# A change to a kernel

A Trainium2 kernel in raw Bass. Each change is traced through the code before it is run; then its result is given, and at the end why.

## The inputs

From the reference program:

~~~python
D_MODEL = 1024
BATCH = 1
SEQ = 512
DEPTH = 1
GLA_HEADS = 4
GLA_KEY_DIM = D_MODEL // 2
GLA_VALUE_DIM = D_MODEL
GLA_HEAD_K = GLA_KEY_DIM // GLA_HEADS
GLA_HEAD_V = GLA_VALUE_DIM // GLA_HEADS
GATE_RANK = 16
GATE_NORMALIZER = 16.0
CHUNK = 64
POOL_GROUPS = 4
POOL_WIDTH = D_MODEL // 2
POOL_GROUP_W = POOL_WIDTH // POOL_GROUPS
POOL_OUT_GROUP_W = D_MODEL // POOL_GROUPS
POOL_WINDOWS = (2, 4, 8, 16)
N_BRANCHES = 2
D_FF = -(-8 * D_MODEL // (3 * 256)) * 256
IN_WIDTH = 2 * GLA_KEY_DIM + 2 * GLA_VALUE_DIM + 2 * GATE_RANK + POOL_WIDTH + N_BRANCHES * D_MODEL
EPS = 1e-6
ATTN_HEADS = 8
ATTN_HEAD_DIM = 64
ATTN_WIDTH = ATTN_HEADS * ATTN_HEAD_DIM
DILATED_PATTERNS = ((128, 1), (512, 4), (2048, 16))
ATTN_BLOCK = 128
N_BUCKETS = 32
MAX_DISTANCE = 2048
NEG_INF = -1e30
HGRN_HEADS = 8
HGRN_KEY_DIM = 128
HGRN_VAL_DIM = 128
HGRN_FDIM = HGRN_HEADS * HGRN_KEY_DIM
HGRN_WIDTH = HGRN_HEADS * HGRN_VAL_DIM
HGRN_CHUNK = 64
_drawn_inputs = setup_inputs
def setup_inputs(seed=0):
    out = dict(first_inputs(seed))
    for name, value in second_inputs(seed + 1).items():
        if name != "x":
            out[name + "_2"] = value
    return out
def setup_inputs(seed=0):
    import zlib
    import numpy as np
    out = dict(_drawn_inputs(seed))
    spreads = {}
    factors = {'b_decay_fwd': 5.754,
     'b_decay_bwd': 5.541,
     'gla_norm': 3.584,
     'b_ada_2': 3.353,
     'norm_g_2': 2.896,
     'hgrn_onorm_g_2': 4.064,
     'hgrn_lb_2': 5.58}
    for name, (base, spread) in spreads.items():
        noise = np.random.default_rng([zlib.crc32(name.encode()), seed]).standard_normal(out[name].shape)
        drawn = base * np.exp(spread * noise) if base else spread * noise
        out[name] = __import__('jax').numpy.asarray(drawn.astype(out[name].dtype))
    for name, factor in factors.items():
        out[name] = (out[name] * factor).astype(out[name].dtype)
    return out
~~~

## The kernel

This version passes the check below. Parts that the changes do not touch are left out, as marked.

~~~python
import concourse.bass as bass
from concourse import mybir
from contextlib import ExitStack
import numpy as np
P = 128
DM = 1024
L = 512
KT = DM // P
TT = L // P
GLA_HEADS, DK, DV, CHUNK = 4, 128, 256, 64
NCH = L // CHUNK
RANK = 16
POOL_WINDOWS = (2, 4, 8, 16)
NG = len(POOL_WINDOWS)
PAD = 8
# ... lines 16 to 21 stand in the diff
PATTERNS = ((128, 1), (512, 4), (2048, 16))
NEG_INF = -1e30
EPS = 1e-6
LEVELS = 7
BW = 640
# ... lines 27 to 36 left out
U_LR, U_HEAD, U_C, U_POOL, U_BR, U_OUT = 0, 1, 17, 23, 24, 28
U_FIN, U_FOUT, U_ATT, U_HG, U_G2 = 32, 54, 70, 78, 94
U_BA, U_BB, U_OUT2, U_END = 102, 104, 108, 112
def first_tile(u):
# ... lines 41 to 46 left out
    if u <= U_ATT:
# ... lines 48 to 53 left out
def shape_constants():
    f = np.float32
    ident = np.eye(P, dtype=f)
# ... lines 57 to 82 left out
def build(nc, inp, out):
# ... lines 84 to 88 left out
    def at(name, kb, shape, dt=f32):
        return nc.alloc_sbuf_tensor_at(name, shape, dt, offset=BASE + int(kb * KB))
    raw = at("raw", 0, [P, 2, 16 * P])
    whi = at("whi", 16, [P, 2, 16 * P], f32r)
    wlo = at("wlo", 32, [P, 2, 16 * P], f32r)
    hhi = at("hhi", 48, [P, KT, L], f32r)
    hlo = at("hlo", 64, [P, KT, L], f32r)
# ... lines 96 to 98 left out
    ident = at("ident", S0, [P, P])
# ... lines 100 to 111 left out
    amax = at("amax", S0 + 3.75, [P, 2, TT])
    xss, xrs = amax[:, 0, :], amax[:, 1, :]
    aden = at("aden", S0 + 4, [P, 2, TT])
    dec = at("dec", S0 + 4.25, [P, 2, NCH])
    relb = at("relb", S0 + 4.375, [P, A_HEADS])
    tick = at("tick", S0 + 3.4375, [1, 8])
    A0 = 101.5
# ... lines 119 to 159 left out
    oa = at("oa", A0, [P, AW // P, L])
    ob = at("ob", A0 + 8, [P, KT, L])
    sga = at("sga", A0 + 24, [P, KT, L])
    sgb = at("sgb", A0 + 40, [P, KT, L])
    aq, ak = at("aq", A0 + 56, [P, L]), at("ak", A0 + 58, [P, L])
    av, az = at("av", A0 + 60, [P, L]), at("az", A0 + 62, [P, L])
# ... lines 166 to 172 stand in the diff
    hw = at("hw", A0 + 68, [P, LEVELS, L])
    hqe, hkd = at("hqe", A0 + 82, [P, L]), at("hkd", A0 + 84, [P, L])
    hkT = at("hkT", A0 + 86, [P, TT, P])
    hit = at("hit", A0 + 88, [P, TT, P])
    hsc = at("hsc", A0 + 90, [P, TT, P])
# ... lines 178 to 186 left out
    bias_dram = nc.dram_tensor("bias_scratch", (A_HEADS, BW), f32, kind="Internal").ap()
    ctx = ExitStack()
    with ctx:
        acc = [ctx.enter_context(nc.psum_tensor(f"acc{b}", [P, L], f32)) for b in range(4)]
        M = [ctx.enter_context(nc.psum_tensor(f"mid{b}", [P, L], f32)) for b in range(4)]
        def sem(name):
            return ctx.enter_context(nc.semaphore(name))
        s_acc_free = [sem(f"acc_free{b}") for b in range(4)]
        s_unit_in = [sem(f"unit_in{b}") for b in range(2)]
        s_ada_in = [sem(f"ada_in{b}") for b in range(2)]
        s_a_out = sem("a_out")
        s_a_tr = sem("a_tr")
        s_acc_full = sem("acc_full")
# ... lines 200 to 217 left out
        s_aexp = sem("aexp")
        s_amax = sem("amax")
        s_aprob = sem("aprob")
        s_apt = sem("apt")
        s_apv = sem("apv")
        s_arec = sem("arec")
        s_av_tr = sem("av_tr")
        s_avt = sem("avt")
# ... lines 226 to 284 left out
        s_logit = sem("logit")
# ... lines 286 to 320 left out
        s_score = sem("score")
        s_silu_c = sem("silu_c")
        s_unit_hi = sem("unit_hi")
        s_unit_lo = sem("unit_lo")
# ... lines 325 to 339 left out
        s_y_tr = sem("y_tr")
        def later(n):
            return not isinstance(n, int) or n > 0
        def nth(n):
# ... lines 344 to 349 stand in the diff
            return t[:, ds(k, 1)] if not isinstance(k, int) else t[:, k:k + 1]
        def vtile(v):
            return v.rearrange("p (a b) -> p a b", b=P)
        def used_before(u, lin=None):
# ... lines 354 to 356 left out
        def split_hi(act, u, slot, n=16 * P, lin=None):
            act.wait_ge(s_unit_in[slot], unit_count(u, slot))
            if later(used_before(u, lin)):
                act.wait_ge(s_acc_full, used_before(u, lin))
            nc.scalar.activation(whi[:, slot, 0:n], raw[:, slot, 0:n], ACT.Copy).then_inc(s_unit_hi, 1)
        def split_lo(pool, u, slot, n=16 * P):
            pool.wait_ge(s_unit_hi, u + 1)
            nc.gpsimd.tensor_tensor(wlo[:, slot, 0:n], raw[:, slot, 0:n], whi[:, slot, 0:n].bitcast(f32),
                                    ALU.subtract).then_inc(s_unit_lo, 1)
        def unit_count(u, slot):
            return 32 * (u // 2 + 1) if isinstance(u, int) else (u - slot) * 16 + 32
        def raw_free(sp, u):
            if later(u - 1):
                sp.wait_ge(s_unit_lo, u - 1)
        def pe_tile(bank, slot, j, nk, ncol, xh, xl):
            for k in range(nk):
                h = whi[:, slot, k * ncol + j * P:k * ncol + (j + 1) * P]
                lo = wlo[:, slot, k * ncol + j * P:k * ncol + (j + 1) * P]
                nc.tensor.matmul(acc[bank][:, :], h, xh[:, k, :], start=(k == 0), stop=False)
# ... lines 376 to 381 stand in the diff
                for k in range(KT):
                    h, lo = whi[:, slot, k * DV:(k + 1) * DV], wlo[:, slot, k * DV:(k + 1) * DV]
                    xs = slice(t * P, (t + 1) * P)
                    nc.tensor.matmul(o, xh[:, k, xs], h, start=(k == 0), stop=False)
                    nc.tensor.matmul(o, xh[:, k, xs], lo, start=False, stop=False)
                    last = nc.tensor.matmul(o, xl[:, k, xs], h, start=False, stop=(k == KT - 1))
            last.then_inc(s_acc_full, 1)
        def kview(w, c0, n):
            return w.rearrange("(k p) n -> p k n", p=P)[:, :, ds(c0, n)]
        def rawk(slot, nk, ncol, j0=0, n=None):
            return raw[:, slot, 0:nk * ncol].rearrange("p (k n) -> p k n", k=nk)[:, :, j0:j0 + (n or ncol)]
        def TL(u0, c, per=0, i=0):
            t = first_tile(u0) + c
            if isinstance(i, int):
                t += per * i
                return t % 4, t + 1, t // 4
            return t % 4, t + 1 + i * per, t // 4 + i * (per // 4)
        def moved(u0, c, per=0, i=0):
            b, _, free = TL(u0, c, per, i)
            return s_acc_free[b], free + 1
        w_in, w_in2 = inp["w_in"][0], inp["w_in_2"][0]
        w_fin, w_fout = inp["w_ffn_in"][0], inp["w_ffn_out"][0]
        def bias_load(eng, i):
            eng.dma_start(abias[:, :, :], bass.AP(tensor=bias_dram.tensor, offset=i * (2 * BW),
                                                  ap=[[1, P], [BW, 2], [1, L]])).then_inc(s_bias_in, 32)
# ... lines 407 to 417 left out
        def _(sp):
            def load(u, slot, src, nk=KT, ncol=2 * P):
                raw_free(sp, u)
                sp.dma_start(rawk(slot, nk, ncol), src).then_inc(s_unit_in[slot], 32)
            def load_pair(u, slot, w, ca, cb):
                raw_free(sp, u)
                sp.dma_start(rawk(slot, KT, 2 * P, 0, P), kview(w, ca, P)).then_inc(s_unit_in[slot], 16)
                sp.dma_start(rawk(slot, KT, 2 * P, P, P), kview(w, cb, P)).then_inc(s_unit_in[slot], 16)
            xn = inp["x"][0].rearrange("(t p) d -> t p d", p=P)
            sp.dma_start(ident[:, :], inp["ident"]).then_inc(s_id_in, 16)
# ... lines 428 to 509 left out
        def _(act):
            A = nc.scalar.activation
            LN_EXP = "natural_log_exp_and_others"
# ... lines 513 to 535 left out
            for t in range(TT):
# ... lines 537 to 539 left out
                A(nsq[:, :, :].rearrange("p a n -> p (a n)"), xnat[:, t, :], ACT.Square,
                  accum_out=xss[:, t:t + 1]).then_inc(s_x_rms, 1)
# ... lines 542 to 555 left out
            b, full, _ = TL(U_LR, 0)
# ... lines 557 to 583 left out
            def head_evict_qk(h):
                for c, dst, sc in ((0, gq, DK ** -0.5), (1, gk, 1.0)):
                    b, full, _ = TL(U_HEAD, c, 8, h)
# ... lines 587 to 590 left out
            def head_evict_ga(h):
                for c in range(2):
                    b, full, _ = TL(U_HEAD, 2 + c, 8, h)
                    act.wait_ge(s_acc_full, full)
                    A(cols(sig_ga, h * 2 + c), acc[b][:, :], ACT.Sigmoid).then_inc(s_acc_free[b], 1)
            def head_evict_v(h):
                for c in range(2):
                    b, full, _ = TL(U_HEAD, 4 + c, 8, h)
# ... lines 599 to 602 left out
            def head_evict_r(h):
                for c in range(2):
                    b, full, _ = TL(U_HEAD, 6 + c, 8, h)
# ... lines 606 to 660 left out
            for j in range(2):
                split_hi(act, U_C + j + 1, (U_C + j + 1) % 2)
                for c in range(2):
                    b, full, _ = TL(U_C, 2 * j + c)
# ... lines 665 to 669 left out
            for j in range(4):
# ... lines 671 to 680 left out
                for c in range(2):
                    b, full, _ = TL(U_C, 4 + 2 * j + c)
# ... lines 683 to 690 left out
            for j in range(4):
                split_hi(act, U_BR + j + 1, (U_BR + j + 1) % 2)
                for c in range(2):
                    k = 2 * j + c
                    act.wait_ge(s_merged, k + 1)
                    A(mhi[:, k, :], sig_ga[:, k, :], ACT.Copy).then_inc(s_merge_hi, 1)
            act.wait_ge(s_merge_lo, KT)
            for j in range(4):
                for k in (2 * j, 2 * j + 1):
                    act.wait_ge(s_x_tr, k + 1)
                    A(xres[:, k, :], M[k % 4][:, :], ACT.Copy).then_inc(s_x_res, 1)
                split_hi(act, U_OUT + j + 1, (U_OUT + j + 1) % 2)
                for k in (2 * j, 2 * j + 1):
                    act.wait_ge(*moved(U_OUT, k))
# ... lines 705 to 708 left out
            def ffn_tile(i, j):
                b, full, _ = TL(U_FIN, 2 * j, 4, i)
                act.wait_ge(s_acc_full, full)
                A(fsg[:, j, :], acc[b][:, :], ACT.Sigmoid).then_inc(s_f_sig, 1)
                bu, _, free = TL(U_FIN, 2 * j + 1, 4, i)
                act.wait_ge(s_acc_free[bu], free + 1)
                A(cols(ahi, i * 2 + j), faa[:, j, :], ACT.Copy).then_inc(s_f_hi, 1)
# ... lines 716 to 724 left out
            with act.Fori(0, 4) as i:
                for j in range(4):
                    v = U_FOUT + 1 + j
                    split_hi(act, v + i * 4, v % 2, FT // 2 * P if j < 3 else 16 * P, lin=first_tile(v - 1) + i * 4)
                    if j % 2:
                        k = i * 2 + j // 2
                        act.wait_ge(*moved(U_FOUT, j, 4, i))
                        act.wait_ge(s_norm_acc, k + nth(1))
                        A(fsg[:, 0, :], cols(xres, k), ACT.Square).then_inc(s_norm_sq, 1)
                        act.wait_ge(s_mid_acc, k + 1)
                        A(fsg[:, 1, :], cols(xres, k), ACT.Square, scale=col(vcol, k + R_NFIN)).then_inc(s_mid_sq, 1)
            def att_split(i, j):
                v = U_ATT + 1 + j
                split_hi(act, v + i * 2, v % 2, lin=first_tile(v - 1) + i * 4)
            nc.scalar.preload_act_table_set(LN_EXP)
            act.wait_ge(s_eps, 2)
            act.wait_ge(s_mid_sum, 1)
            A(nsq[:, 1, :], M[1][:, :], ACT.Ln, bias=eps2_col[:, :]).then_inc(s_mid_step, 1)
            act.wait_ge(s_mid_step, 2)
            A(nsq[:, 1, :], nsq[:, 1, :], ACT.Exp, scale=-0.5).then_inc(s_mid_step, 1)
            norm_rs(1)
            act.wait_ge(s_mod, 3)
            norm_hi(1, att_split, shift=True)
            def att_copy(i, c, dst, scale=1.0):
                b, full, _ = TL(U_ATT, c, 4, i)
                act.wait_ge(s_acc_full, full)
                A(dst[:, :], acc[b][:, :], ACT.Copy, scale=scale).then_inc(s_acc_free[b], 1)
            def att_evict0(i, first=False):
                if later(i):
                    act.wait_ge(s_score, i * 8)
                att_copy(i, 0, aq, AE ** -0.5)
                att_copy(i, 1, ak)
            def att_evict1(i):
                if later(i):
                    act.wait_ge(s_av_tr, i)
                att_copy(i, 2, av)
                b, full, _ = TL(U_ATT, 3, 4, i)
                act.wait_ge(s_acc_full, full)
                if later(i):
                    act.wait_ge(s_a_out, i + 1)
# ... lines 765 to 806 stand in the diff
            def hg_evict_f(h):
                b, full, _ = TL(U_HG, 1, 4, h)
                act.wait_ge(s_acc_full, full)
                if later(h):
                    act.wait_ge(s_h_b, h)
                A(hf[:, :], acc[b][:, :], ACT.Sigmoid).then_inc(s_acc_free[b], 1)
            def hg_evict_q(h):
                b, full, _ = TL(U_HG, 0, 4, h)
                act.wait_ge(s_acc_full, full)
                if later(h):
                    act.wait_ge(s_h_op, h * 2)
                    act.wait_ge(s_h_w, h * 7)
                    act.wait_ge(s_h_score, h * 8 - 7)
                A(hq[:, :], acc[b][:, :], ACT.Sigmoid).then_inc(s_hq_sig, 1)
# ... lines 821 to 832 stand in the diff
                act.wait_ge(s_h_fg, g * 2 + 2)
                A(hf[:, :], hf[:, :], ACT.Ln).then_inc(s_h_ln, 1)
                act.wait_ge(s_h_df, g * 8 + 1)
                A(hkd[:, :], hkd[:, :], ACT.Exp).then_inc(s_h_ex, 1)
                act.wait_ge(s_h_b, g + 1)
                A(dec[:, 0, 0:TT], hb[:, :].rearrange("p (n c) -> p n c", c=P)[:, :, P - 1], ACT.Exp)\
                    .then_inc(s_h_ex, 1)
                for lev in range(LEVELS):
                    act.wait_ge(s_h_df, g * 8 + 2 + lev)
                    A(hw[:, lev, :], hw[:, lev, :], ACT.Exp).then_inc(s_h_lex, 1)
            def hg_query(g):
                if later(g):
                    act.wait_ge(s_h_o, g)
                A(hqe[:, :], hb[:, :], ACT.Exp).then_inc(s_h_ex, 1)
            def hg_copies(g):
                act.wait_ge(s_h_itr, g + 1)
                A(hit[:, :, :].rearrange("p t v -> p (t v)"), M[0][:, :], ACT.Copy).then_inc(s_h_cp, 1)
                act.wait_ge(s_h_ktr, g + 1)
                A(hkT[:, :, :].rearrange("p t k -> p (t k)"), M[1][:, :], ACT.Copy).then_inc(s_h_cp, 1)
            def hg_square(g):
                act.wait_ge(s_h_o, g + 1)
                A(hsq[:, :], M[2][:, :], ACT.Square).then_inc(s_h_sq, 1)
            def hg_rs(g):
                act.wait_ge(s_h_sum, g + 1)
# ... lines 857 to 867 stand in the diff
                A((sga if k < KT else sgb)[:, k % KT, :], acc[b][:, :], ACT.Sigmoid).then_inc(s_acc_free[b], 1)
            def hg_iteration(g, last=False):
                hg_factors(g)
                hg_evict_i(g)
                if later(g):
# ... lines 873 to 875 left out
                else:
                    hg_split(g + 1, 0)
                if later(g):
# ... lines 879 to 888 left out
                else:
                    hg_split(g + 1, 1)
# ... lines 891 to 894 left out
            with act.Fori(1, H_HEADS - 1) as g:
# ... lines 896 to 898 left out
            for j in range(2, 8):
# ... lines 900 to 904 left out
                if j == 5:
                    act.wait_ge(s_h_out, H_HEADS + 1)
                    for k in range(AW // P):
                        A(oahi[:, k, :], oa[:, k, :], ACT.Copy).then_inc(s_oa_hi, 1)
            for k in range(KT):
                A(hhi[:, k, :], ob[:, k, :], ACT.Copy).then_inc(s_ob_hi, 1)
            for u in range(U_BA, U_OUT2):
                split_hi(act, u + 1, (u + 1) % 2)
                if u >= U_BB:
                    for c in range(2):
                        k = 2 * (u - U_BB) + c
                        act.wait_ge(s_merge2, k + 1)
                        A(nhi[:, k, :], sgb[:, k, :], ACT.Copy).then_inc(s_n_hi, 1)
            def out_tile(k):
                act.wait_ge(*moved(U_OUT2, k))
                norm_square(2, k)
                A(yT[:, k, :], xres[:, k, :], ACT.Copy, scale=vcol[:, R_FG + k:R_FG + k + 1]).then_inc(s_yT, 1)
# ... lines 922 to 927 left out
            nc.scalar.preload_act_table_set(LN_EXP)
            act.wait_ge(s_norm_sum, 3)
            A(xss, M[3][:, 0:TT], ACT.Ln, bias=eps_col[:, :]).then_inc(s_norm_ln, 1)
            act.wait_ge(s_norm_ln, 3)
            A(xrs, xss, ACT.Exp, scale=-0.5).then_inc(s_norm_rs, 1)
            act.wait_ge(s_norm_rs, 3)
            act.wait_ge(s_y_nat, KT)
            for t in (2, 3):
                A(ynat[:, t, :], ynat[:, t, :], ACT.Copy, scale=xrs[:, t:t + 1]).then_inc(s_y_act, 1)
# ... lines 937 to 944 stand in the diff
            V.memset(eps2_col[:, :], EPS * EPS).then_inc(s_eps, 1)
            V.memset(one_col[:, :], 1.0).then_inc(s_means, 1)
            for t, width in ((mean_dm, DM), (mean_dv, DV), (mean_p, P)):
                V.memset(t[:, :], 1.0 / width).then_inc(s_means, 1)
# ... lines 949 to 953 left out
            def norm_add(n, k):
# ... lines 955 to 959 left out
                V.tensor_tensor(nacc[:, :], nacc[:, :], nsq[:, k % 2, :], ALU.add).then_inc(s_norm_acc, 1)
            def norm_split(n, g, rs=nrs, shift=False):
                def low(k):
                    dve.wait_ge(s_norm_hi, nth(n + 1) + k + 1)
                    h = hhi[:, k, :].bitcast(f32)
                    if shift:
                        V.scalar_tensor_tensor(hlo[:, k, :], nht[:, k % 2, :], mod[:, k:k + 1], h, ALU.add,
                                               ALU.subtract).then_inc(s_norm_lo, 1)
                    else:
                        V.tensor_tensor(hlo[:, k, :], nht[:, k % 2, :], h, ALU.subtract).then_inc(s_norm_lo, 1)
# ... lines 970 to 981 left out
            for k in range(KT):
                dve.wait_ge(s_norm_hi, k + 1)
                V.scalar_tensor_tensor(hlo[:, k, :], x_bank(k)[:, :], vcol[:, R_NM + k:R_NM + k + 1],
                                       hhi[:, k, :].bitcast(f32), ALU.mult, ALU.subtract).then_inc(s_norm_lo, 1)
            dve.wait_ge(s_vcol, 1)
            for i in range(8):
                dve.wait_ge(s_la_abs, i + 1)
                V.tensor_scalar(lt[:, 1, i % 2, :], M[i % 4][:, :], vcol[:, R_BF + i:R_BF + i + 1], 0.0,
                                ALU.add, ALU.min).then_inc(s_la_min, 1)
# ... lines 991 to 997 left out
                V.tensor_tensor_scan(o, rst[:, :], a, 0.0, ALU.mult, ALU.add).then_inc(s_b_ready, 1)
# ... lines 999 to 1007 left out
            V.tensor_tensor(lbt[:, 5, :], lbt[:, 3, :], lbt[:, 4, :], ALU.add).then_inc(s_lb, 1)
            dve.wait_ge(s_lb, 5)
            V.reciprocal(lbt[:, 5, :], lbt[:, 5, :]).then_inc(s_lb, 1)
# ... lines 1011 to 1013 left out
            V.tensor_scalar(lbt[:, 1, :], lbt[:, 0, :], -1.0, 1.0, ALU.mult, ALU.add).then_inc(s_lb, 1)
            def gla_derive(h):
                dve.wait_ge(*moved(U_HEAD, 0, 8, h))
# ... lines 1017 to 1032 left out
            def head_r(h):
                for c in range(2):
                    b, _, _ = TL(U_HEAD, 6 + c, 8, h)
# ... lines 1036 to 1063 left out
            def gla_final(g):
# ... lines 1065 to 1068 left out
                for j in range(2):
                    b, _, free = TL(U_HEAD, 6 + j, 8, g)
# ... lines 1071 to 1127 left out
            for k in range(KT):
                b, full, free = TL(U_POOL, k)
# ... lines 1130 to 1136 left out
            for k in range(KT):
                b, full, free = TL(U_BR, k)
# ... lines 1139 to 1147 left out
            for k in range(KT):
                b, full, free = TL(U_OUT, k)
# ... lines 1150 to 1155 left out
            def ada_tile(n, slot):
                w = ada[:, slot, :, :]
                dve.wait_ge(s_ada_in[slot], (n - slot) * 8 + 16)
# ... lines 1159 to 1161 left out
                V.tensor_tensor(w[:, 0:4, :], w[:, 0:4, :], w[:, 4:8, :], ALU.add).then_inc(s_ada_step, 1)
                dve.wait_ge(s_ada_step, n * 3 + 2)
                V.tensor_tensor(w[:, 0:2, :], w[:, 0:2, :], w[:, 2:4, :], ALU.add).then_inc(s_ada_step, 1)
                dve.wait_ge(s_ada_step, n * 3 + 3)
                V.tensor_tensor(w[:, 0, :], w[:, 0, :], w[:, 1, :], ALU.add).then_inc(s_ada_sum, 1)
            dve.wait_ge(s_silu_c, 1)
            with dve.Fori(0, FT // 2) as i:
                for j in range(2):
                    ada_tile(i * 2 + j, j)
                    bg, _, gfree = TL(U_FIN, 2 * j, 4, i)
                    bu, full, ufree = TL(U_FIN, 2 * j + 1, 4, i)
                    dve.wait_ge(s_f_sig, i * 2 + j + 1)
                    V.tensor_tensor(fsg[:, j, :], fsg[:, j, :], acc[bg][:, :], ALU.mult)\
                        .then_inc(s_acc_free[bg], 1)
                    dve.wait_ge(s_acc_full, full)
                    dve.wait_ge(s_acc_free[bg], gfree + 1)
                    V.tensor_tensor(faa[:, j, :], fsg[:, j, :], acc[bu][:, :], ALU.mult)\
                        .then_inc(s_acc_free[bu], 1)
# ... lines 1180 to 1186 left out
            def ffn_out(i):
                for j in range(4):
                    b, full, _ = TL(U_FOUT, j, 4, i)
                    dve.wait_ge(s_acc_full, full)
                    if j:
                        dve.wait_ge(s_acc_free[(b - 1) % 4], TL(U_FOUT, j - 1, 4, i)[2] + 1)
                    x = cols(xres, i * 2 + j // 2)
                    V.tensor_tensor(x, x, acc[b][:, :], ALU.add).then_inc(s_acc_free[b], 1)
                    if j % 2:
# ... lines 1196 to 1198 left out
                        V.tensor_tensor(faa[:, 0, :], faa[:, 0, :], fsg[:, 0, :], ALU.add).then_inc(s_norm_acc, 1)
                        dve.wait_ge(s_mid_sq, k + 1)
                        dve.wait_ge(s_mid_acc, k + 1)
                        V.tensor_tensor(faa[:, 1, :], faa[:, 1, :], fsg[:, 1, :], ALU.add).then_inc(s_mid_acc, 1)
# ... lines 1203 to 1206 left out
            V.tensor_tensor(mod[:, :], M[2][:, 0:24], vcol[:, R_ADA:R_ADA + 24], ALU.add).then_inc(s_mod, 1)
            dve.wait_ge(s_mod, 1)
            V.scalar_tensor_tensor(g2_col, mod[:, KT:2 * KT], 1.0, vcol[:, R_NG2:R_NG2 + KT], ALU.add, ALU.mult)\
# ... lines 1210 to 1212 left out
            with dve.Fori(1, 4) as i:
# ... lines 1214 to 1216 left out
            V.scalar_tensor_tensor(fsg[:, 0, :], faa[:, 0, :], EPS, faa[:, 1, :], ALU.mult, ALU.add)\
                .then_inc(s_mid_step, 1)
            dve.wait_ge(s_mid_step, 3)
            dve.wait_ge(s_mod, 3)
            norm_split(1, lambda k: small[:, k:k + 1], nsq[:, 1, :], shift=True)
            dve.wait_ge(s_norm_rs, 2)
            dve.wait_ge(s_norm_ht, nth(1) + KT)
# ... lines 1224 to 1263 stand in the diff
                att_head_pair(i - 1)
                att_z(i)
            att_head_pair(A_HEADS // 2 - 1)
            V.memset(hrst[:, :], 1.0).then_inc(s_hrst, 1)
            dve.wait_ge(s_hrst, 1)
            V.memset(hrst[:, :].rearrange("p (n c) -> p n c", c=P)[:, :, 0], 0.0).then_inc(s_hrst, 1)
            def hg_gate(dst, sigmoid, c, h):
                b, _, _ = TL(U_HG, c, 4, h)
                dve.wait_ge(sigmoid, h + 1)
                V.tensor_tensor(dst[:, :], dst[:, :], acc[b][:, :], ALU.mult).then_inc(s_acc_free[b], 1)
            def hg_factors(g):
                dve.wait_ge(*moved(U_HG, 0, 4, g))
                dve.wait_ge(*moved(U_HG, 1, 4, g))
                dve.wait_ge(s_lb, 8)
                V.tensor_scalar(hf[:, :], hf[:, :], col(lbt[:, 1, :], g), col(lbt[:, 0, :], g), ALU.mult, ALU.add)\
                    .then_inc(s_h_fg, 1)
                dve.wait_ge(s_h_fg, g * 2 + 1)
                V.tensor_scalar(hk[:, :], hf[:, :], -1.0, 1.0, ALU.mult, ALU.add).then_inc(s_h_fg, 1)
                dve.wait_ge(s_h_ln, g + 1)
                dve.wait_ge(s_hrst, 2)
                V.tensor_tensor_scan(hb[:, :], hrst[:, :], hf[:, :], 0.0, ALU.mult, ALU.add).then_inc(s_h_b, 1)
# ... lines 1285 to 1341 left out
            def hg_final(g):
# ... lines 1343 to 1346 left out
                b, _, free = TL(U_HG, 3, 4, g)
# ... lines 1348 to 1373 left out
            for k in range(KT):
                b, full, _ = TL(U_BA, k)
# ... lines 1376 to 1378 left out
            for k in range(KT):
                b, full, free = TL(U_BB, k)
# ... lines 1381 to 1395 left out
            for k in range(KT):
                for m in {4: (0, 1), 5: (2,), 6: (3,), 7: (4, 5)}.get(k, ()):
                    y_evict(m)
                b, full, _ = TL(U_OUT2, k)
# ... lines 1400 to 1410 left out
        def _(pool):
# ... lines 1412 to 1437 left out
        def _(pe):
            mm = nc.tensor.matmul
            def tile(u0, c, slot, j, per=0, i=0, nk=KT, ncol=2 * P, xh=hhi, xl=hlo):
                b, _, free = TL(u0, c, per, i)
                if later(free):
                    pe.wait_ge(s_acc_free[b], free)
                pe_tile(b, slot, j, nk, ncol, xh, xl)
            def unit_as_ready(u0, slot, ready, base, per=2, xh=hhi, xl=hlo, nk=KT):
                banks = []
                for j in range(per):
                    b, _, free = TL(u0, j)
# ... lines 1449 to 1459 left out
            def units(u0, n, xh=hhi, xl=hlo, nk=KT, ncol=2 * P, ready=None, base=0):
                per = ncol // P
                for m in range(n):
                    pe.wait_ge(s_unit_lo, u0 + m + 1)
                    if m == 0 and ready is not None:
                        unit_as_ready(u0, u0 % 2, ready, base, per, xh, xl, nk)
                        continue
                    for j in range(per):
                        tile(u0, per * m + j, (u0 + m) % 2, j, nk=nk, ncol=ncol, xh=xh, xl=xl)
# ... lines 1469 to 1490 left out
            b, _, _ = TL(U_LR, 0)
# ... lines 1492 to 1548 left out
            def gla_out(g):
                pe.wait_ge(s_gst, g * 14 + 14)
                for j in range(2):
                    js = slice(j * P, (j + 1) * P)
                    for t in range(TT):
                        mm(M[j][:, t * P:(t + 1) * P], gv[:, t, js], ga_sc[:, t, :], start=(t == 0), stop=False,
                           skip_group_check=True)
# ... lines 1556 to 1558 left out
                    for n in range(NCH - 1):
                        last = mm(M[j][:, n * CHUNK:(n + 1) * CHUNK], st[:, 1, NCH - 2 - n, js],
                                  qe[:, 1, n * CHUNK:(n + 1) * CHUNK], start=False, stop=(n == NCH - 2),
                                  skip_group_check=True)
# ... lines 1563 to 1566 left out
            def head_values(h, c):
                b, _, free = TL(U_HEAD, 4 + c, 8, h)
# ... lines 1569 to 1599 left out
            pe.wait_ge(s_unit_lo, U_C + 1 + 1)
# ... lines 1601 to 1603 left out
            for m in range(2, 6):
                pe.wait_ge(s_unit_lo, U_C + m + 1)
# ... lines 1606 to 1611 left out
            pe.wait_ge(s_unit_lo, U_POOL + 1)
            for gr_ in range(NG):
                pe.wait_ge(s_p_lo, gr_ + 1)
                for j in range(2):
                    b, _, free = TL(U_POOL, 2 * gr_ + j)
                    if later(free):
                        pe.wait_ge(s_acc_free[b], free)
                    ws = slice(gr_ * 2 * P + j * P, gr_ * 2 * P + (j + 1) * P)
                    mm(acc[b][:, :], whi[:, 1, ws], phi[:, gr_, :], start=True, stop=False)
                    mm(acc[b][:, :], whi[:, 1, ws], plo[:, gr_, :], start=False, stop=False)
                    mm(acc[b][:, :], wlo[:, 1, ws], phi[:, gr_, :], start=False, stop=True)\
                        .then_inc(s_acc_full, 1)
# ... lines 1624 to 1635 left out
            def ada_tile(n, slot):
                pe.wait_ge(s_ada_sum, n + 1)
                mm(M[2][:, ds(n, 1)], ada[:, slot, 0, :], one_col[:, :], start=True, stop=True,
                   skip_group_check=True).then_inc(s_ada_used, 1)
            norm_mean(0)
            def gate_up(i, j):
                pe.wait_ge(s_unit_lo, i * 2 + U_FIN + j + 1)
# ... lines 1643 to 1645 left out
            units(U_FIN, 1, ready=s_norm_lo, base=nth(1))
            ada_tile(0, 0)
            gate_up(0, 1)
            with pe.Fori(1, FT // 2) as i:
                for j in range(2):
                    gate_up(i, j)
            def ffn_out(i, j):
                half = FT // 2
                ks = slice(j % 2 * half, (j % 2 + 1) * half)
                pe.wait_ge(s_unit_lo, i * 4 + U_FOUT + j + 1)
# ... lines 1656 to 1658 left out
            for j in range(4):
                ffn_out(0, j)
            ada_tile(FT, 0)
            ada_tile(FT + 1, 1)
            with pe.Fori(1, 4) as i:
# ... lines 1664 to 1730 stand in the diff
            def hg_scores(g):
                if isinstance(g, int) and g == 0:
                    pe.wait_ge(s_a_out, A_HEADS // 2 + 1)
                pe.wait_ge(s_h_out, g + 1)
                pe.wait_ge(s_h_rs, g + 1)
                pe.wait_ge(*moved(U_HG, 2, 4, g))
                for t in range(TT):
                    last = nc.tensor.transpose(M[0][:, t * P:(t + 1) * P], hi_[:, t * P:(t + 1) * P], ident[:, :])
                last.then_inc(s_h_itr, 1)
                pe.wait_ge(s_h_op, g * 2 + 1)
                for t in range(TT):
                    last = nc.tensor.transpose(M[1][:, t * P:(t + 1) * P], hkd[:, t * P:(t + 1) * P], ident[:, :])
                last.then_inc(s_h_ktr, 1)
                for n in range(LEVELS + 1):
                    if n == 0:
                        pe.wait_ge(*moved(U_HG, 0, 4, g))
# ... lines 1747 to 1753 left out
                    for t in range(TT):
                        ts = slice(t * P, (t + 1) * P)
                        if n == 0:
                            last = mm(M[2][:, ts], hk[:, ts], hq[:, ts], start=True, stop=True)
# ... lines 1758 to 1762 left out
                for n in range(TT - 1):
                    last = mm(M[3][:, n * P:(n + 1) * P], hkT[:, n, :], hit[:, n, :], start=True, stop=True)
                last.then_inc(s_h_kv, 1)
            def hg_out(g):
# ... lines 1767 to 1769 left out
                for t in range(TT):
                    mm(M[2][:, t * P:(t + 1) * P], hit[:, t, :], hsc[:, t, :], start=(t == 0), stop=False,
                       skip_group_check=True)
                for t in range(1, TT):
                    last = mm(M[2][:, t * P:(t + 1) * P], hst[:, t - 1, :], hqe[:, t * P:(t + 1) * P], start=False,
                              stop=(t == TT - 1), skip_group_check=True)
                last.then_inc(s_h_o, 1)
            def hg_sum(g):
                pe.wait_ge(s_h_sq, g + 1)
                mm(M[3][:, :], mean_p[:, :], hsq[:, :], start=True, stop=True).then_inc(s_h_sum, 1)
            def hg_iteration(g, u0=None):
                if u0 is None:
                    u, base, h = (g + 1) * 2 + U_HG, U_HG, g + 1
                else:
                    u, base, h = u0, u0, 0
                pe.wait_ge(s_unit_lo, u + 1)
                tile(base, 0, 0, 0, 4, h)
                if later(g):
                    hg_sum(g - 1)
                tile(base, 1, 0, 1, 4, h)
                pe.wait_ge(s_unit_lo, u + 2)
                tile(base, 2, 1, 0, 4, h)
# ... lines 1792 to 1798 stand in the diff
            hg_iteration(H_HEADS - 1, U_G2)
            pe.wait_ge(s_unit_lo, U_G2 + 3)
            tile(U_G2, 4, 0, 0)
            hg_sum(H_HEADS - 1)
            tile(U_G2, 5, 0, 1)
            units(U_G2 + 3, 5)
            units(U_BA, 2, oahi, oalo, nk=AW // P, ncol=L, ready=s_oa_lo)
            units(U_BB, 4, ready=s_ob_lo)
            def y_transpose(k):
# ... lines 1808 to 1810 left out
                for t in range(TT):
                    last = nc.tensor.transpose(M[k % 3][:, t * P:(t + 1) * P], yT[:, k, t * P:(t + 1) * P], ident[:, :])
                last.then_inc(s_y_tr, 1)
            units(U_OUT2, 2, nhi, nlo, ready=s_n_lo)
# ... lines 1815 to 1817 left out
            pe.wait_ge(s_unit_lo, U_OUT2 + 3)
# ... lines 1819 to 1822 left out
            pe.wait_ge(s_unit_lo, U_OUT2 + 4)
# ... lines 1824 to 1830 left out
            for t in range(TT):
                last = mm(M[3][:, t:t + 1], nacc[:, t * P:(t + 1) * P], mean_dm[:, 0:1], start=True, stop=True,
                          skip_group_check=True)
# ... lines 1834 to 1853 left out
~~~

## The check

Each version is built for the chip and then run in the instruction-level simulator with its race detector on. The run must end, and the outputs must be finite and agree with the reference within bounds. A version can fail by a data race, a semaphore race, a deadlock, NaN or inf, wrong values, a read of memory that it has not written, or a refusal by the build. The simulator fills memory that was never written with NaN and refuses most reads of bytes that still belong to an earlier tile.

## Change 1, to the kernel above

~~~diff
--- before.py
+++ after.py
@@ -16,6 +16,7 @@
 D_FF = 2816
 FT = D_FF // P
 A_HEADS, AE = 8, 64
+Q_ORDER = (3, 2, 0, 1)
 AW = A_HEADS * AE
 H_HEADS = 8
 N_BUCKETS, MAX_DISTANCE = 32, 2048
@@ -166,7 +167,7 @@
     avt = at("avt", A0 + 64, [P, TT, P])
     abias = at("abias", A0 + 66, [P, 2, L])
     apr = at("apr", A0 + 70, [P, 2, TT, L])
-    apt = at("apt", A0 + 86, [P, TT, L])
+    apt = [at(f"apt{a}", A0 + 86 + 8 * a, [P, TT, L]) for a in range(2)]
     hq, hf = at("hq", A0 + 56, [P, L]), at("hf", A0 + 58, [P, L])
     hi_, hz = at("hi_", A0 + 60, [P, L]), at("hz", A0 + 62, [P, L])
     hk, hb = at("hk", A0 + 64, [P, L]), at("hb", A0 + 66, [P, L])
@@ -344,6 +345,8 @@
             return n * KT
         def x_bank(k):
             return acc[k] if k < 4 else M[k - 4]
+        def score_bank(q, a):
+            return {3: (a, 0), 2: (2 + a, 0), 0: (2 + a, 3 * P), 1: (a, 0)}[q]
         def cols(t, k):
             return t[:, ds(k, 1), :].rearrange("p a n -> p (a n)") if not isinstance(k, int) else t[:, k, :]
         def col(t, k):
@@ -376,6 +379,15 @@
                 nc.tensor.matmul(acc[bank][:, :], h, xl[:, k, :], start=False, stop=False)
                 last = nc.tensor.matmul(acc[bank][:, :], lo, xh[:, k, :], start=False, stop=(k == nk - 1))
             last.then_inc(s_acc_full, 1)
+        def pe_part(bank, slot, j, k0, k1):
+            for k in range(k0, k1):
+                ws = slice(k * 2 * P + j * P, k * 2 * P + (j + 1) * P)
+                nc.tensor.matmul(acc[bank][:, :], whi[:, slot, ws], hhi[:, k, :], start=(k == 0), stop=False)
+                nc.tensor.matmul(acc[bank][:, :], whi[:, slot, ws], hlo[:, k, :], start=False, stop=False)
+                last = nc.tensor.matmul(acc[bank][:, :], wlo[:, slot, ws], hhi[:, k, :], start=False,
+                                        stop=(k == KT - 1))
+            if k1 == KT:
+                last.then_inc(s_acc_full, 1)
         def pe_values(bank, slot, pair, xh, xl):
             for t in (2 * pair, 2 * pair + 1):
                 o = acc[bank][:, (t % 2) * DV:(t % 2 + 1) * DV]
@@ -765,42 +777,42 @@
                 A(az[:, :], acc[b][:, :], ACT.Sigmoid).then_inc(s_az_sig, 1)
             def att_vt(g):
                 act.wait_ge(s_av_tr, g + 1)
-                A(avt[:, :, :].rearrange("p t v -> p (t v)"), M[3][:, :], ACT.Copy).then_inc(s_avt, 1)
-            def att_exp(g, a):
-                for q in range(TT):
+                A(avt[:, :, :].rearrange("p t v -> p (t v)"), M[1][:, :], ACT.Copy).then_inc(s_avt, 1)
+            def att_exp(g):
+                for m, q in enumerate(Q_ORDER):
                     n = (q + 1) * P
-                    act.wait_ge(s_amax, g * 8 + a * 4 + q + 1)
-                    A(apr[:, a, q, 0:n], apr[:, a, q, 0:n], ACT.Exp, bias=amax[:, a, q:q + 1],
-                      accum_out=aden[:, a, q:q + 1]).then_inc(s_aexp, 1)
-            def att_pt(g, a):
-                act.wait_ge(s_apv, g * 2 + a + 1)
-                for q in range(TT):
-                    act.wait_ge(s_a_tr, g * 8 + a * 4 + q + 1)
-                    A(apt[:, 0:q + 1, q * P:(q + 1) * P], M[q % 3][:, 0:(q + 1) * P].rearrange("p (j c) -> p j c", c=P),
-                      ACT.Copy).then_inc(s_apt, 1)
+                    act.wait_ge(s_amax, g * TT + m + 1)
+                    for a in range(2):
+                        A(apr[:, a, q, 0:n], apr[:, a, q, 0:n], ACT.Exp, bias=amax[:, a, q:q + 1],
+                          accum_out=aden[:, a, q:q + 1]).then_inc(s_aexp, 1)
+            def att_pt(g):
+                if later(g):
+                    act.wait_ge(s_apv, g + 1)
+                for m, q in enumerate(Q_ORDER):
+                    for a in range(2):
+                        act.wait_ge(s_a_tr, g * 8 + 2 * m + a + 1)
+                        b, c0 = score_bank(q, a) if q != 1 else (0, a * 2 * P)
+                        A(apt[a][:, 0:q + 1, q * P:(q + 1) * P],
+                          M[b][:, c0:c0 + (q + 1) * P].rearrange("p (j c) -> p j c", c=P), ACT.Copy)\
+                            .then_inc(s_apt, 1)
             att_evict0(0)
             att_split(0, 1)
             att_evict1(0)
-            def att_iteration(i, units):
-                g = i - 1
-                if units:
-                    att_split(i, 0)
-                att_vt(g)
-                att_exp(g, 0)
-                att_pt(g, 0)
-                if units:
-                    att_evict0(i)
-                    att_split(i, 1)
-                att_exp(g, 1)
-                if units:
-                    act.wait_ge(s_logit, i * 8)
-                    bias_load(act, i)
-                att_pt(g, 1)
-                if units:
-                    att_evict1(i)
+            def att_softmax(i):
+                att_split(i, 0)
+                nc.scalar.preload_act_table_set(LN_EXP)
+                att_exp(i - 1)
+            def att_iteration(i):
+                att_softmax(i)
+                att_evict0(i)
+                act.wait_ge(s_logit, i * 8)
+                bias_load(act, i)
+                att_split(i, 1)
+                att_pt(i - 1)
+                att_vt(i - 1)
+                att_evict1(i)
             with act.Fori(1, A_HEADS // 2) as i:
-                att_iteration(i, True)
-            att_iteration(A_HEADS // 2, False)
+                att_iteration(i)
             def hg_split(h, j):
                 v = U_HG + 1 + j
                 split_hi(act, v + h * 2, v % 2, lin=first_tile(v - 1) + h * 4)
@@ -821,12 +833,16 @@
             def hg_evict_i(g):
                 b, full, _ = TL(U_HG, 2, 4, g)
                 act.wait_ge(s_acc_full, full)
+                if not later(g):
+                    act.wait_ge(s_av_tr, A_HEADS // 2)
                 A(hi_[:, :], acc[b][:, :], ACT.Copy).then_inc(s_acc_free[b], 1)
             def hg_evict_z(g):
                 b, full, _ = TL(U_HG, 3, 4, g)
                 act.wait_ge(s_acc_full, full)
                 if later(g):
                     act.wait_ge(s_h_out, g + 1)
+                else:
+                    act.wait_ge(s_a_out, A_HEADS // 2 + 1)
                 A(hz[:, :], acc[b][:, :], ACT.Sigmoid).then_inc(s_hz_sig, 1)
             def hg_factors(g):
                 nc.scalar.preload_act_table_set(LN_EXP)
@@ -857,11 +873,13 @@
                 A(hrs[:, :], M[3][:, :], ACT.Ln, bias=eps_col[:, :]).then_inc(s_h_rl, 1)
                 act.wait_ge(s_h_rl, g + 1)
                 A(hrs[:, :], hrs[:, :], ACT.Exp, scale=-0.5).then_inc(s_h_rs, 1)
-            act.wait_ge(s_a_out, A_HEADS // 2 + 1)
-            hg_split(0, 0)
+            att_softmax(A_HEADS // 2)
+            act.wait_ge(s_score, A_HEADS // 2 * 8)
             hg_evict_q(0)
             hg_evict_f(0)
             hg_split(0, 1)
+            att_pt(A_HEADS // 2 - 1)
+            att_vt(A_HEADS // 2 - 1)
             def gate_evict(k):
                 b, full, _ = TL(U_G2, k)
                 act.wait_ge(s_acc_full, full)
@@ -937,8 +955,8 @@
         @block.vector
         def _(dve):
             V = nc.vector
-            def hold():
-                V.memset(tick[:, 0:1], 0.0)
+            def hold(a=0):
+                V.memset(tick[:, a * 6:a * 6 + 1], 0.0)
             for n, started in enumerate((s_gfin, s_a_out, s_apv, s_h_out, s_h_rs)):
                 V.memset(tick[:, n + 1:n + 2], 0.0).then_inc(started, 1)
             V.memset(eps_col[:, :], EPS).then_inc(s_eps, 1)
@@ -1224,40 +1242,40 @@
             for k in range(KT):
                 V.scalar_tensor_tensor(xres[:, k, :], xres[:, k, :], vcol[:, R_NFIN + k:R_NFIN + k + 1], nrs[:, :],
                                        ALU.mult, ALU.mult).then_inc(s_x_mid, 1)
-            def att_logits(g, a):
+            def att_logits(g):
                 dve.wait_ge(s_bias_in, g * 32 + 32)
-                for q in range(TT):
+                for m, q in enumerate(Q_ORDER):
                     n = (q + 1) * P
-                    dve.wait_ge(s_score, g * 8 + a * 4 + q + 1)
-                    hold()
-                    V.tensor_tensor_reduce(out=apr[:, a, q, 0:n], in0=M[q][:, 0:n], in1=abias[:, a, n - 1::-1],
-                                           scale=1.0, scalar=NEG_INF, op0=ALU.add, op1=ALU.max,
-                                           accum_out=amax[:, a, q:q + 1]).then_inc(s_logit, 1)
-                    dve.wait_ge(s_logit, g * 8 + a * 4 + q + 1)
-                    V.tensor_scalar(amax[:, a, q:q + 1], amax[:, a, q:q + 1], -1.0, None, ALU.mult)\
-                        .then_inc(s_amax, 1)
-            def att_normalise(g, a):
-                for q in range(TT):
+                    for a in range(2):
+                        b, c0 = score_bank(q, a)
+                        dve.wait_ge(s_score, g * 8 + 2 * m + a + 1)
+                        hold(a)
+                        V.tensor_tensor_reduce(out=apr[:, a, q, 0:n], in0=M[b][:, c0:c0 + n],
+                                               in1=abias[:, a, n - 1::-1], scale=1.0, scalar=NEG_INF, op0=ALU.add,
+                                               op1=ALU.max, accum_out=amax[:, a, q:q + 1]).then_inc(s_logit, 1)
+                    dve.wait_ge(s_logit, g * 8 + 2 * m + 2)
+                    V.tensor_scalar(amax[:, :, q], amax[:, :, q], -1.0, None, ALU.mult).then_inc(s_amax, 1)
+            def att_normalise(g):
+                for m, q in enumerate(Q_ORDER):
                     n = (q + 1) * P
-                    dve.wait_ge(s_aexp, g * 8 + a * 4 + q + 1)
-                    V.reciprocal(aden[:, a, q:q + 1], aden[:, a, q:q + 1]).then_inc(s_arec, 1)
-                    dve.wait_ge(s_arec, g * 8 + a * 4 + q + 1)
-                    V.tensor_scalar(apr[:, a, q, 0:n], apr[:, a, q, 0:n], aden[:, a, q:q + 1], None, ALU.mult)\
-                        .then_inc(s_aprob, 1)
+                    dve.wait_ge(s_aexp, g * 8 + 2 * m + 2)
+                    V.reciprocal(aden[:, :, q], aden[:, :, q]).then_inc(s_arec, 1)
+                    dve.wait_ge(s_arec, g * TT + m + 1)
+                    for a in range(2):
+                        V.tensor_scalar(apr[:, a, q, 0:n], apr[:, a, q, 0:n], aden[:, a, q:q + 1], None, ALU.mult)\
+                            .then_inc(s_aprob, 1)
             def att_out(g):
-                dve.wait_ge(s_apv, g * 2 + 3)
+                dve.wait_ge(s_apv, g + 2)
                 b, _, free = TL(U_ATT, 3, 4, g)
                 dve.wait_ge(s_acc_free[b], free + 1)
-                V.tensor_tensor(cols(oa, g), az[:, :], M[3][:, :], ALU.mult).then_inc(s_a_out, 1)
+                V.tensor_tensor(cols(oa, g), az[:, :], M[2][:, :], ALU.mult).then_inc(s_a_out, 1)
             def att_z(i):
                 b, _, _ = TL(U_ATT, 3, 4, i)
                 dve.wait_ge(s_az_sig, i + 1)
                 V.tensor_tensor(az[:, :], az[:, :], acc[b][:, :], ALU.mult).then_inc(s_acc_free[b], 1)
             def att_head_pair(g):
-                att_logits(g, 0)
-                att_normalise(g, 0)
-                att_logits(g, 1)
-                att_normalise(g, 1)
+                att_logits(g)
+                att_normalise(g)
                 att_out(g)
             att_z(0)
             with dve.Fori(1, A_HEADS // 2) as i:
@@ -1664,67 +1682,77 @@
                 for j in range(4):
                     ffn_out(i, j)
             norm_mean(1)
+            def tile_part(c, slot, j, i, k0, k1):
+                b, _, free = TL(U_ATT, c, 4, i)
+                if k0 == 0:
+                    pe.wait_ge(s_acc_free[b], free)
+                pe_part(b, slot, j, k0, k1)
+            def att_scores(g, first, end):
+                if first == 0:
+                    pe.wait_ge(*moved(U_ATT, 0, 4, g))
+                    pe.wait_ge(*moved(U_ATT, 1, 4, g))
+                for m in range(first, end):
+                    q = Q_ORDER[m]
+                    for a in range(2):
+                        b, c0 = score_bank(q, a)
+                        r = slice(a * AE, (a + 1) * AE)
+                        if m == 1 and a == 0:
+                            pe.wait_ge(s_a_out, g + 1)
+                        if m == 3:
+                            pe.wait_ge(s_logit, g * 8 + a + 1)
+                        mm(M[b][:, c0:c0 + (q + 1) * P], aq[r, q * P:(q + 1) * P], ak[r, 0:(q + 1) * P], start=True,
+                           stop=True).then_inc(s_score, 1)
+            def att_transposes(g, first, end):
+                for m in range(first, end):
+                    q = Q_ORDER[m]
+                    for a in range(2):
+                        b, c0 = score_bank(q, a) if q != 1 else (0, a * 2 * P)
+                        pe.wait_ge(s_aprob, g * 8 + 2 * m + a + 1)
+                        if m == 0:
+                            pe.wait_ge(s_logit, g * 8 + 8)
+                        if m == 3:
+                            pe.wait_ge(s_apt, g * 8 + 1)
+                        for j in range(q + 1):
+                            last = nc.tensor.transpose(M[b][:, c0 + j * P:c0 + (j + 1) * P],
+                                                       apr[:, a, q, j * P:(j + 1) * P], ident[:, :])
+                        last.then_inc(s_a_tr, 1)
             def att_values(g):
-                pe.wait_ge(s_a_out, g + 1)
+                pe.wait_ge(s_apt, g * 8 + 2)
                 pe.wait_ge(*moved(U_ATT, 2, 4, g))
                 for t in range(TT):
-                    last = nc.tensor.transpose(M[3][:, t * P:(t + 1) * P], av[:, t * P:(t + 1) * P], ident[:, :])
+                    last = nc.tensor.transpose(M[1][:, t * P:(t + 1) * P], av[:, t * P:(t + 1) * P], ident[:, :])
                 last.then_inc(s_av_tr, 1)
-            def att_scores(g, a):
-                pe.wait_ge(*moved(U_ATT, 0, 4, g))
-                pe.wait_ge(*moved(U_ATT, 1, 4, g))
-                r = slice(a * AE, (a + 1) * AE)
-                for q in range(TT):
-                    if a == 0 and q == 3:
-                        pe.wait_ge(s_avt, g + 1)
-                    if a == 1 and q < 3:
-                        pe.wait_ge(s_apt, g * 8 + (4, 2, 3)[q])
-                    mm(M[q][:, 0:(q + 1) * P], aq[r, q * P:(q + 1) * P], ak[r, 0:(q + 1) * P], start=True, stop=True)\
-                        .then_inc(s_score, 1)
-            def att_transposes(g, a):
-                for q in range(TT):
-                    pe.wait_ge(s_aprob, g * 8 + a * 4 + q + 1)
-                    if q == 3:
-                        pe.wait_ge(s_apt, g * 8 + a * 4 + 1)
-                    for j in range(q + 1):
-                        last = nc.tensor.transpose(M[q % 3][:, j * P:(j + 1) * P], apr[:, a, q, j * P:(j + 1) * P],
-                                                   ident[:, :])
-                    last.then_inc(s_a_tr, 1)
-            def att_pv(g, a):
-                pe.wait_ge(s_apt, g * 8 + a * 4 + 4)
-                pe.wait_ge(s_logit, g * 8 + 8)
-                r = slice(a * AE, (a + 1) * AE)
+            def att_pv(g):
+                pe.wait_ge(s_apt, g * 8 + 8)
+                pe.wait_ge(s_avt, g + 1)
                 for j in range(TT):
-                    last = mm(M[3][r, j * P:L], avt[:, j, r], apt[:, j, j * P:L], start=(j == 0), stop=(j == TT - 1))
+                    for a in range(2):
+                        r = slice(a * AE, (a + 1) * AE)
+                        last = mm(M[2][r, j * P:L], avt[:, j, r], apt[a][:, j, j * P:L], start=(j == 0),
+                                  stop=(j == TT - 1), skip_group_check=True)
                 last.then_inc(s_apv, 1)
-            def att_iteration(i, with_units, attend):
+            def att_iteration(i):
                 g = i - 1
-                if with_units and attend:
-                    pe.wait_ge(s_unit_lo, i * 2 + U_ATT + 1)
-                    tile(U_ATT, 0, 0, 0, 4, i)
-                if attend:
-                    att_values(g)
-                    att_scores(g, 0)
-                if with_units and attend:
-                    tile(U_ATT, 1, 0, 1, 4, i)
-                if attend:
-                    att_transposes(g, 0)
-                    att_scores(g, 1)
-                if with_units:
-                    pe.wait_ge(s_unit_lo, i * 2 + U_ATT + 1 + 1)
-                    tile(U_ATT, 2, 1, 0, 4, i)
-                if attend:
-                    att_pv(g, 0)
-                    att_transposes(g, 1)
-                if with_units:
-                    tile(U_ATT, 3, 1, 1, 4, i)
-                if attend:
-                    att_pv(g, 1)
+                pe.wait_ge(s_unit_lo, i * 2 + U_ATT + 1)
+                tile(U_ATT, 0, 0, 0, 4, i)
+                att_scores(g, 0, 3)
+                tile_part(1, 0, 1, i, 0, KT // 2)
+                att_scores(g, 3, 4)
+                tile_part(1, 0, 1, i, KT // 2, KT)
+                pe.wait_ge(s_unit_lo, i * 2 + U_ATT + 2)
+                tile(U_ATT, 2, 1, 0, 4, i)
+                att_transposes(g, 0, 3)
+                tile_part(3, 1, 1, i, 0, KT // 2)
+                att_transposes(g, 3, 4)
+                att_values(g)
+                tile_part(3, 1, 1, i, KT // 2, KT)
+                att_pv(g)
             units(U_ATT, 1, ready=s_norm_lo, base=nth(2))
-            att_iteration(0, True, False)
-            with pe.Fori(1, A_HEADS // 2) as i:
-                att_iteration(i, True, True)
-            att_iteration(A_HEADS // 2, False, True)
+            pe.wait_ge(s_unit_lo, U_ATT + 2)
+            tile(U_ATT, 2, 1, 0, 4)
+            tile(U_ATT, 3, 1, 1, 4)
+            with pe.Fori(1, A_HEADS // 2 + 1) as i:
+                att_iteration(i)
             def right_halves(t, lev):
                 half = 1 << lev
                 return t.rearrange("p (n c) -> p n c", c=2 * half)[:, :, half:]
@@ -1792,7 +1820,6 @@
                 hg_scores(g)
                 tile(base, 3, 1, 1, 4, h)
                 hg_out(g)
-            units(U_HG, 2)
             hg_iteration(0)
             with pe.Fori(1, H_HEADS - 1) as g:
                 hg_iteration(g)
~~~

### Trace

1. Hunks in order.
- `Q_ORDER = (3, 2, 0, 1)`.
- `apt` becomes two tensors of [128, 4, 512] fp32, at A0+86 and A0+94.
- `score_bank(q, a)`: q3→M[a] col 0, q2→M[2+a] col 0, q0→M[2+a] col 384, q1→M[a] col 0.
- `pe_part`: half an accumulation group in `acc`.
- ACT attention: both heads per step, `att_vt` reads M[1], new order.
- `hg_evict_i`, `hg_evict_z`: first-trip waits on `s_av_tr`, `s_a_out`.
- ACT tail: last pair interleaved with HG unit 0.
- `hold(a)` writes `tick` column 0 or 6.
- DVE: new banks, `att_out` reads M[2], new counts.
- PE: new scores, transposes, values (M[1]), PV (M[2]); loop runs i=1..4; `units(U_HG, 2)` removed.

2. Space. `apt[1]` ends at 101.5+94+8 = 203.5 KiB above BASE. BASE and the allocation list are partly left out, so the total cannot be formed. Which later tensors alias A0+94..102 is also left out. `tick` is [1, 8], so column 6 is in range and not among the columns 1..5 used by the starting memsets.

3. Counts per pair g. `s_score`, `s_logit`, `s_aexp`, `s_aprob`, `s_a_tr`, `s_apt`: 8 each, index 2m+a+1. `s_amax`, `s_arec`: 4 each, waits `g * TT + m + 1`. `s_apv` starts at 1 and gains 1 per pair: `att_out` waits g+2 (2 for g=0, 5 for g=3), `att_pt` waits g+1, the previous PV. Consistent.

4. Does i=4 stand in for `units(U_HG, 2)`? U_HG − U_ATT = 8 = 4·2 units, so `s_unit_lo` waits 79 and 80, slots 0 and 1 (78 even). `att_split(4, 0)` gives v = 71+8 = 79 = U_HG+1, the same unit as `hg_split(0, 0)`; `lin` matches if `first_tile(U_HG)` = `first_tile(U_ATT)`+16. That function is mostly left out.

5. Row tiles. The scores have K=64: `aq[r, ...]` with r = 0:64 for a=0 and 64:128 for a=1, so the two heads are different row tiles. The Trainium skill, "PSUM — Partial Sum Buffer", states that two row tiles may not write one bank at the same time and that software must synchronise them. PE order for g: q3a0→M0, q3a1→M1, q2a0→M2, q2a1→M3, q0a0→M2[384:], q0a1→M3[384:], later q1a0→M0, q1a1→M1. Even banks get only a=0, odd banks only a=1. No bank takes both row tiles.

6. Is a score bank written while DVE reads it? The order of increments: q2a0 is score 3 into M2[0:384], q2a1 is score 4 into M3[0:384], q0a0 is score 5 into M2[384:512], q0a1 is score 6 into M3[384:512]. DVE, m=1, a=0: `dve.wait_ge(s_score, g * 8 + 2 * m + a + 1)` is g·8+3, then `in0=M[b][:, c0:c0 + n]` reads M2[0:384]. That wait covers score 3, not score 5. On PE, the waits inside `att_scores` are `m == 1 and a == 0` on `s_a_out` and `m == 3` on `s_logit`; m=2 has none. So the matmul into M2[384:512] and the DVE read of M2[0:384] have no order in either direction. Both span all 128 partitions, so every quadrant is shared.

7. Could another wait close it? Before the m=1 read DVE waits `s_bias_in`, `s_score` ≥1, ≥2, `s_logit` ≥2, `s_score` ≥3, all with g·8 added; none implies score 5. `hold(a)` is a one-element memset in SBUF and waits on nothing from PE. The same PSUM page states that different columns of one bank and quadrant still collide between a TensorE write and a VectorE read, and that the guard must be by bank. In time the PE matmul would usually finish while DVE is still on the two 512-column q3 reductions, but that is timing, not order. The same gap holds for M3: read after score 4, write at score 6. It first appears at g=0, in PE trip i=1: DVE waits 3, the write is number 5. In the old code each q had a bank of its own during scores.

8. Values in that bank: `start=True` of q0 clears the written-bits of M2, not the data, and q2 is a finished single-matmul group. The numbers in [0:384] stay.

9. q1 scores overwrite M0, M1: `pe.wait_ge(s_logit, g * 8 + a + 1)` covers the q3 logits. For g>0, M0 was last read by `att_pt(g-1)` and M1 by `att_vt(g-1)`; `att_pv(g-1)` waited `s_apt` 8 and `s_avt`, earlier on PE. M2 is covered by `s_a_out` g+1, M3 by the same `s_apt` wait.

10. Transposes. m=0 waits `s_logit` g·8+8, so all DVE score reads are done. Increments: 1 M0, 2 M1, 3 M2[0:384], 4 M3[0:384], 5 M2[384:], 6 M3[384:], 7 M0[0:256], 8 M0[256:512]. ACT `att_pt` reads M2[0:384] after `s_a_tr` g·8+3, while transpose 5 waits only `s_aprob` g·8+5. ACT's read and that PE write into M2 are unordered; M3 likewise. For q1: ACT reads M0[0:256] after count 7, and transpose 8 writes M0[256:512] after `s_aprob` 8 and `s_apt` g·8+1 only. A third same-bank pair, and here the two are close in time, since count 7 releases ACT just as PE starts transpose 8.

11. `att_values` writes M1 after `s_apt` g·8+2, the copy of q3a1; q1 goes to M0, so M1 is free. `att_pv` waits `s_apt` g·8+8 and `s_avt`. Its heads write partitions 0:64 and 64:128 of M2, different quadrants, so each `start=(j == 0)` clears only its own; j=0 writes all 512 columns.

12. Deadlock? ACT trip i: `split_hi` of unit slot 1 waits on tiles of trip i−1; exp waits logits, which need all 8 scores, which PE issues before waiting on `s_unit_lo` i·2+72, and that split precedes exp. `att_evict0(i)` needs tiles 0, 1 of i, also before. `att_evict1` waits `s_av_tr` i and tile 3, both reached after `att_pt`. `s_a_out` i+1 needs PV, which needs `att_vt`, earlier on ACT. No cycle. In the tail, `hg_evict_q(0)` and `hg_evict_f(0)` need tiles 0, 1 of i=4 and DVE's `hg_gate` comes later without blocking `att_pt`.

13. Tail aliases. `hq`, `hf` over `aq`, `ak`: `s_score` 32. `hi_` over `av`: `s_av_tr` 4. `hz` over `az`: `s_a_out` 5. DVE's `hk`, `hb` follow `att_out(3)` in DVE order, and that waited on PV. ACT writes to `hw`, `hkd` wait `s_h_df`, whose DVE lines are left out. `bias_load` follows `s_logit` i·8.

14. Weighing. Counts, deadlock and accumulation flags close. What stays open is bank sharing: PE writes M2[384:512] (score 5) unordered against the DVE read of M2[0:384] released at score 3, met first at g=0; then the same pattern in the transposes against ACT on M2, M3 and M0. These are missing orders on every schedule, though whether the detector reports disjoint columns of one bank depends on its tracking by bank. The forecast is a PSUM bank conflict in the first head pair.

Verdict before the run: it fails with a data race (chance of passing: 35 in 100).

### Result

The version failed with a data race.

~~~text
PsumBankConflict: PSUM bank conflict (core 0): DVE READ(mid2) and the earlier PE WRITE(mid2) both use PSUM bank 6, partitions 0-31, and nothing orders them: the earlier instruction is PE instruction #3760 and engine DVE is only synchronized with PE instructions through #3758.
Prior Instruction I-5902 :  PE Matmult out=[dt.float32@mid2_set+384:[[512, 128], [1, 128]]] in=[dt.float32@ak_119_set:[[512, 64], [1, 128]], dt.float32@aq_118_set:[[512, 64], [1, 128]]] start_tensor_calc=True stop_tensor_calc=True tile_size=(64, 128) tile_position=(0, 0)  update:S[score]++1
Current Instruction I-2717 : DVE TENSOR_TENSOR_REDUCE_ADD_MAX out=[dt.float32@apr_124_set+1024:[[4096, 128], [1, 384]], dt.float32@amax_69_set+2:[[8, 128], [1, 1]]] in=[dt.float32@mid2_set:[[512, 128], [1, 384]], dt.float32@abias_123_set+383:[[1024, 128], [-1, 384]], -1000000000000000000000000000000, 1] isa_opcode=174 verify=True op_name=TENSOR_TENSOR_REDUCE_ADD_MAX rd1_en=True subdim=0 shape=CustomDveShape.TTSS imm2=0.0 row=1 perf_max=0 stateful=False 
~~~

## Trying a fix

Steps 6 and 7 found it: PE #3760 writes `mid2_set+384`, score 5, while DVE, synchronized through #3758, reads mid2 columns 0:384. Each reader must wait for its bank's last write. Step 10's pairs in `att_pt` need the same: counts 5, 6 for q2 and 8 for q1.

~~~diff
--- before.py
+++ after.py
@@ -791,5 +791,5 @@
                 for m, q in enumerate(Q_ORDER):
                     for a in range(2):
-                        act.wait_ge(s_a_tr, g * 8 + 2 * m + a + 1)
+                        act.wait_ge(s_a_tr, g * 8 + ((1, 2), (5, 6), (5, 6), (8, 8))[m][a])
                         b, c0 = score_bank(q, a) if q != 1 else (0, a * 2 * P)
                         A(apt[a][:, 0:q + 1, q * P:(q + 1) * P],
@@ -1249,5 +1249,5 @@
                     for a in range(2):
                         b, c0 = score_bank(q, a)
-                        dve.wait_ge(s_score, g * 8 + 2 * m + a + 1)
+                        dve.wait_ge(s_score, g * 8 + ((1, 2), (5, 6), (5, 6), (7, 8))[m][a])
                         hold(a)
                         V.tensor_tensor_reduce(out=apr[:, a, q, 0:n], in0=M[b][:, c0:c0 + n],
~~~

Every write into a shared bank now precedes its first read. No cycle appears: PE issues scores 3 to 6 without needing their logits, and transposes 5 to 8 need all exps, which ACT issues first, and at most `s_apt` g·8+1. The totals of all semaphores stay unchanged. The remaining risk is a fault hidden behind this one, chiefly a left-out alias of `apt[1]` or the tail's order; a pass is more likely than not. Chance of passing: 77 in 100.

The patched version passed the check.

The run confirms both edits together: the patch cures both gaps. The `s_a_tr` edit was not tested alone, and the patched version was not run on a chip. It gives up the overlap of the q0 writes with the q2 reads. "Each reader must wait" is too strong: a PE wait on `s_logit` at m=2 would also do. "Every write into a shared bank now precedes its first read" is false of q1's scores in M0 and M1 and of q1's transposes in M0: they come after the reads of q3, and PE's waits on `s_logit` and `s_apt` order them. "Transposes 5 to 8 need all exps" is true of 7 and 8 only, as 5 and 6 need the first six. In PE's order transposes 5 to 8 also stand behind the `s_unit_lo` wait of tile 2, and 7 and 8 behind the `s_acc_free` wait of tile 3. The split and the eviction that these need come before `att_pt` on ACT and before `att_head_pair` on DVE, so no cycle follows.

## Why change 1 failed

The rule stands in the message and in the Trainium skill, "PSUM — Partial Sum Buffer": two engines in one bank and quadrant collide even on disjoint columns. Before the change each q had its own `M[q]` for the scores, and where two transposes shared M[0], PE waited on `s_apt` before the second. On a chip an overlap raises `PSUM_COLLISION` and returns wrong data; whether these two overlap in time is not run.

The trace in hindsight. Steps 6 and 7 decided it, and their conclusions hold, with two slips that change nothing: step 7's "all with g·8 added" is wrong for `s_bias_in`, whose wait is g·32+32, and step 6's list of waits leaves out the two `moved` waits at `first == 0`, which are on ACT's copies into `aq` and `ak`. The result settles the doubt of step 14: the detector tracks by bank and reports disjoint columns. The gap of step 10, ACT copies against transposes in M2, M3 and M0, is closed in the patched version; as a failure it is not run. Steps 2, 4 and 13 rested on left-out lines; the patched version leaves the lines they examined unchanged and passed. The remark in step 7 on who usually finishes first was a guess.

To carry over. When a change packs two matmul or transpose outputs into column ranges of one PSUM bank in a shared 32-partition quadrant, list every TensorE write into that bank by its semaphore count. Each VectorE or ScalarE read must wait for the last such write, or the later write must wait for the read, even where the columns are disjoint.
